# A change to a kernel

A Trainium2 kernel in Tile. Each change is traced through the code before it is run; then its result is given, and at the end why.

## The inputs

From the reference program:

~~~python
D_MODEL = 1024
BATCH = 1
SEQ = 1024
DEPTH = 1
DEC_BATCH = 8
DEC_SEQ = 1
PAST_LEN = 8192
PAGE_SIZE = 128
N_META = 16
D_MIX = D_MODEL
HG_WIDTH = D_MIX // 2
HG_HEAD_DIM = 128
HG_HEADS = HG_WIDTH // HG_HEAD_DIM
HG_CHUNK = 64
SSM_WIDTH = D_MIX - HG_WIDTH
SSM_HEAD_DIM = 64
SSM_HEADS = SSM_WIDTH // SSM_HEAD_DIM
SSM_GROUPS = 2
SSM_STATE = 128
SSM_CHUNK = 128
CONV_WIDTH = 4
CONV_DIM = SSM_WIDTH + 2 * SSM_GROUPS * SSM_STATE
D_FF = 2816
D_IN_PROJ = 4 * HG_WIDTH + SSM_WIDTH + CONV_DIM + SSM_HEADS
SPLITS = (HG_WIDTH, 2 * HG_WIDTH, 3 * HG_WIDTH, 4 * HG_WIDTH,
          4 * HG_WIDTH + SSM_WIDTH, 4 * HG_WIDTH + SSM_WIDTH + CONV_DIM)
EPS = 1e-6
kernel_name = 'hymba_hgrn2_mamba2_macaron_step'
_drawn_inputs = setup_inputs
def setup_inputs(seed: int = 0) -> dict:
    key = jax.random.key(seed)
    ks = jax.random.split(key, 32)
    f32 = jnp.float32
    def nrm(k, shape, scale):
        return scale * jax.random.normal(k, shape, f32)
    L = DEPTH
    dt0 = jnp.exp(jax.random.uniform(ks[20], (L, SSM_HEADS), f32, math.log(1e-3), math.log(1e-1)))
    return {
        'x_prompt': nrm(ks[0], (BATCH, SEQ, D_MODEL), 1.0),
        'x_sample': nrm(ks[1], (DEC_BATCH, DEC_SEQ, D_MODEL), 1.0),
        'state_hgrn': nrm(ks[2], (L, DEC_BATCH, HG_HEADS, HG_HEAD_DIM, HG_HEAD_DIM), 0.3),
        'state_ssm': nrm(ks[3], (L, DEC_BATCH, SSM_HEADS, SSM_HEAD_DIM, SSM_STATE), 0.1),
        'state_conv': nrm(ks[4], (L, DEC_BATCH, CONV_WIDTH - 1, CONV_DIM), 1.0),
        'meta_tokens': nrm(ks[5], (N_META, D_MODEL), 1.0),
        'lb_logits': nrm(ks[6], (L + 1, HG_WIDTH), 0.5),
        'norm_ffn1': 1.0 + nrm(ks[7], (L, D_MODEL), 0.02),
        'w_ffn1_gate': nrm(ks[8], (L, D_MODEL, D_FF), D_MODEL ** -0.5),
        'w_ffn1_up': nrm(ks[9], (L, D_MODEL, D_FF), D_MODEL ** -0.5),
        'w_ffn1_down': nrm(ks[10], (L, D_FF, D_MODEL), D_FF ** -0.5),
        'norm_mix': 1.0 + nrm(ks[11], (L, D_MODEL), 0.02),
        'w_in': nrm(ks[12], (L, D_MODEL, D_IN_PROJ), D_MODEL ** -0.5),
        'hg_norm': 1.0 + nrm(ks[13], (L, HG_WIDTH), 0.02),
        'conv_w': nrm(ks[14], (L, CONV_WIDTH, CONV_DIM), CONV_WIDTH ** -0.5),
        'conv_b': nrm(ks[15], (L, CONV_DIM), 0.01),
        'dt_bias': dt0 + jnp.log(-jnp.expm1(-dt0)),
        'a_log': jnp.log(jax.random.uniform(ks[21], (L, SSM_HEADS), f32, 1.0, 16.0)),
        'd_skip': 1.0 + nrm(ks[16], (L, SSM_HEADS), 0.1),
        'ssm_norm': 1.0 + nrm(ks[17], (L, SSM_WIDTH), 0.02),
        'w_out': nrm(ks[18], (L, D_MIX, D_MODEL), D_MIX ** -0.5),
        'norm_ffn2': 1.0 + nrm(ks[19], (L, D_MODEL), 0.02),
        'w_ffn2_gate': nrm(ks[22], (L, D_MODEL, D_FF), D_MODEL ** -0.5),
        'w_ffn2_up': nrm(ks[23], (L, D_MODEL, D_FF), D_MODEL ** -0.5),
        'w_ffn2_down': nrm(ks[24], (L, D_FF, D_MODEL), D_FF ** -0.5),
        'norm_final': 1.0 + nrm(ks[25], (D_MODEL,), 0.02),
    }
def setup_inputs(seed=0):
    import zlib
    import numpy as np
    out = dict(_drawn_inputs(seed))
    spreads = {}
    factors = {'norm_ffn1': 4.262,
     'hg_norm': 8.0,
     'conv_b': 4.043,
     'ssm_norm': 5.452,
     'norm_ffn2': 8.0,
     'norm_final': 2.804}
    for name, (base, spread) in spreads.items():
        noise = np.random.default_rng([zlib.crc32(name.encode()), seed]).standard_normal(out[name].shape)
        drawn = base * np.exp(spread * noise) if base else spread * noise
        out[name] = __import__('jax').numpy.asarray(drawn.astype(out[name].dtype))
    for name, factor in factors.items():
        out[name] = (out[name] * factor).astype(out[name].dtype)
    return out
~~~

## The kernel

This version passes the check below. Parts that the changes do not touch are left out, as marked.

~~~python
import math
from contextlib import ExitStack
import concourse.bass as bass
import concourse.tile as tile
from concourse import mybir
from concourse.masks import make_identity
from concourse._compat import with_exitstack
F32 = mybir.dt.float32
F32R = mybir.dt.float32r
U8 = mybir.dt.uint8
AF = mybir.ActivationFunctionType
ALU = mybir.AluOpType
PSUM = bass.MemoryType.PSUM
DRAM = bass.MemoryType.DRAM
P = 128
D = 1024
KT = D // P
NM = 16
SEQ = 1024
TP = NM + SEQ
NS = 8
T = TP + NS
DFF = 2816
EPS = 1e-6
Q = T // 4
CHUNKS = [(0, 350), (350, 350), (700, 348)]
TO = T - NM
CHUNKS_O = [(NM, 344), (NM + 344, 344), (NM + 688, 344)]
CW = 350
SW = 1056
# ... lines 31 to 36 left out
class Pack:
    def __init__(self, K, tag="s"):
        self.K = K
        self.tag = tag
        self.left = 0
    def tile(self, shape, dt=F32):
# ... lines 43 to 55 left out
class Core:
    def __init__(self, ctx, tc):
        self.nc = tc.nc
        self.tc = tc
        ent = ctx.enter_context
        self.const = ent(tc.tile_pool(name="const", bufs=1))
        self.wsp = ent(tc.tile_pool(name="wsp", bufs=6))
        self.tmp = ent(tc.tile_pool(name="tmp", bufs=2))
        self.sml = ent(tc.tile_pool(name="sml", bufs=2))
        self.mis = ent(tc.tile_pool(name="mis", bufs=4, space=PSUM))
        self.dram = ent(tc.tile_pool(name="dr", bufs=1, space=DRAM))
        self.big = ent(tc.tile_pool(name="big", bufs=1))
        self.n = 0
        self.junk = None
        self.tokens(T)
        self.banks_ = ent(ExitStack())
        self.banks(1)
    def tokens(self, n):
        self.T, self.Q = n, n // 4
# ... lines 75 to 83 left out
        c, ps = self.junk
# ... lines 85 to 89 left out
    def slot(self, tag, w=SW, dt=F32):
        t = self.big.tile([P, SW], dt, tag=tag, name=self.uid(tag), bufs=SLOTS[tag])
        return t[:, :w]
# ... lines 93 to 95 left out
    def raw(self, w=512):
# ... lines 97 to 104 left out
    def psm(self):
        return self.mis.tile([P, 512], F32, tag="mis", name=self.uid("mis"))
    def pack(self, tag="s"):
        return Pack(self, tag)
    def ws(self, dt=F32R):
        return self.wsp.tile([P, 1024], dt, tag="ws", name=self.uid("ws"))
    def weights(self, ap):
        n, c = 512 // ap.shape[-1], ap.shape[-1]
        out = []
        for part in [ap[:, b] for b in range(ap.shape[1])] if len(ap.shape) == 4 else [ap[:, k : k + n] for k in range(0, ap.shape[1], n)]:
            raw = self.raw()
# ... lines 116 to 118 left out
    def split_w(self, raw, t=None):
# ... lines 120 to 126 left out
    def mm3(self, ps, whi, wlo, xhi, xlo, first, last, more=False):
        mm = self.nc.tensor.matmul
        mm(ps, whi, xhi, start=first, stop=False, skip_group_check=more)
        mm(ps, whi, xlo, start=False, stop=False, skip_group_check=more)
        mm(ps, wlo, xhi, start=False, stop=last, skip_group_check=more)
    def rstd(self, out, ps, w, after=None):
        nc = self.nc
        if after is not None:
# ... lines 135 to 140 left out
        nc.scalar.activation(q, ps, AF.Ln, bias=self.eps)
        nc.scalar.activation(r, q, AF.Exp, scale=-0.5, bias=self.lna)
        def newton():
            nc.vector.scalar_tensor_tensor(q, r, -1.0, r, ALU.mult, ALU.mult)
            nc.vector.scalar_tensor_tensor(q, ps, EPS, q, ALU.add, ALU.mult)
            nc.vector.scalar_tensor_tensor(out, q, 3.0 * 2.0 ** (-2.0 / 3.0), r, ALU.add, ALU.mult)
        return newton
def rstd_wide(K, v, r, after):
# ... lines 149 to 151 left out
    with K.tc.issue_after(ld.ins):
        n = v.shape[1] // 2
# ... lines 154 to 160 left out
        nc.vector.scalar_tensor_tensor(r, v, 3.0 * 2.0 ** (-2.0 / 3.0), r, ALU.add, ALU.mult)
class Norm:
    def __init__(self, K, h, spread=None):
        self.K, self.h, self.spread = K, h, spread
        self.rt = {}
        self.sq = {}
        self.newton = {}
    def r(self, q):
        if self.spread:
            return self.spread.quarter(q)
        return self.rt[q // 2][:, (q % 2) * self.K.Q : (q % 2) * self.K.Q + self.K.Q]
    def add(self, k, q):
        K = self.K
        hs = self.h[k][:, q * self.K.Q : q * self.K.Q + self.K.Q]
        if q not in self.sq:
            self.sq[q] = K.t(self.K.Q)
            self.an = K.nc.scalar.activation(self.sq[q], hs, AF.Square)
        else:
            t = K.t(self.K.Q)
            self.an = K.nc.scalar.activation(t, hs, AF.Square)
            K.nc.gpsimd.tensor_add(self.sq[q], self.sq[q], t)
    def begin(self, q, table=True):
        K = self.K
        if not self.spread and q // 2 not in self.rt:
            self.rt[q // 2] = K.t(2 * self.K.Q)
        ps = K.psm()
        K.nc.tensor.matmul(ps[:, :self.K.Q], K.ones[D], self.sq[q], start=True, stop=True)
        self.newton[q] = K.rstd(self.r(q), ps[:, :self.K.Q], self.K.Q, self.an if table else None)
    def end(self, q):
        self.begin(q)
# ... lines 191 to 193 left out
    def begin_half(self, half):
        K = self.K
        nc = K.nc
        ps = [K.psm()[:, :self.K.Q] for i in range(2)]
        r, l = K.t(2 * self.K.Q), K.t(2 * self.K.Q)
        for i in range(2):
            nc.tensor.matmul(ps[i], K.ones[D], self.sq[2 * half + i], start=True, stop=True)
            nc.scalar.activation(l[:, i * self.K.Q : i * self.K.Q + self.K.Q], ps[i], AF.Ln, bias=K.eps)
        nc.scalar.activation(r, l, AF.Exp, scale=-0.5, bias=K.lna)
        def newton():
            nc.vector.scalar_tensor_tensor(l, r, -1.0, r, ALU.mult, ALU.mult)
            for i in range(2):
                li = l[:, i * self.K.Q : i * self.K.Q + self.K.Q]
                nc.vector.scalar_tensor_tensor(li, ps[i], EPS, li, ALU.add, ALU.mult)
            out = self.spread.tile()[:, half * 2 * self.K.Q : half * 2 * self.K.Q + 2 * self.K.Q]
            nc.vector.scalar_tensor_tensor(out, l, 3.0 * 2.0 ** (-2.0 / 3.0), r, ALU.add, ALU.mult)
        self.newton[half, half] = newton
class Spread:
    def __init__(self, K):
        self.K = K
        self.t = None
    def tile(self):
        if self.t is None:
            self.t = self.K.slot("u", self.K.T)
# ... lines 218 to 222 left out
def new_x(K):
    K.xhi, K.xlo = ([K.slot("u", T, F32R) for k in range(KT)] for i in range(2))
def plain_x(K, norm, wcol, q):
    cs = slice(q * K.Q, q * K.Q + K.Q)
    xn = {}
    def job(k):
        if k < KT:
            xn[k] = K.t(K.Q)
            K.nc.vector.scalar_tensor_tensor(xn[k], norm.h[k][:, cs], wcol[:, k : k + 1], norm.r(q), ALU.mult, ALU.mult)
            K.nc.scalar.copy(K.xhi[k][:, cs], xn[k])
# ... lines 233 to 235 left out
ORDER = (1, 6, 2, 5, 7, 3, 4)
class Blocks:
    def __init__(self, K, half):
        self.K, self.half = K, half
        self.b, self.op = {}, {}
    def new(self, p):
        self.b[p] = self.K.slot("u", self.K.T)
        return self.b[p]
    def scaled(self, h, wcol, ps):
        for p in ps:
            k0, n = {1: (0, 0), 7: (0, 1), 2: (4, 0), 3: (4, 1)}[p]
            q = 2 * self.half + n
            t = self.new(p)
            for k in range(4):
                self.K.nc.scalar.activation(t[:, k * self.K.Q : k * self.K.Q + self.K.Q], h[k0 + k][:, q * self.K.Q : q * self.K.Q + self.K.Q], AF.Identity, scale=wcol[:, k0 + k : k0 + k + 1])
    def sum_(self, p):
        x, y = {5: (7, 1), 6: (3, 5), 7: (3, 7), 4: (2, 6)}[p]
        x, y = self.b[x], self.b[y]
        t = self.b[p] if p == 7 else self.new(p)
        self.K.nc.vector.tensor_sub(t, x, y)
    def cast(self, p):
        hi = self.K.slot("u", self.K.T, F32R)
        self.op[p] = hi, None
        self.K.nc.scalar.copy(hi, self.b[p])
    def low(self, p):
        hi = self.op[p][0]
        lo = self.K.slot("u", self.K.T, F32R)
        self.op[p] = hi, lo
        self.K.nc.vector.tensor_sub(lo, self.b[p], hi.bitcast(F32))
def proj(K, wh, wl, evac, chunks=CHUNKS):
    for c0, w in chunks:
        ps = K.psum()[:, :w]
        for k in range(KT):
            K.mm3(ps, wh[k], wl[k], K.xhi[k][:, c0 : c0 + w], K.xlo[k][:, c0 : c0 + w], k == 0, k == KT - 1)
        evac(c0, w, ps)
def proj_first(K, units):
    for c in CHUNKS:
        for wh, wl, evac in units:
            proj(K, wh, wl, evac, (c,))
class Fill:
    def __init__(self, K, units):
        self.K = K
        self.units = units
        self.done = set()
        self.jobs, self.period, self.n = [], 1, 0
        self.steps = self.run()
    def run(self):
        K = self.K
# ... lines 284 to 286 left out
        for i, (name, _, begin, seq) in enumerate(self.units):
            weights = ahead
            evs = begin()
            ahead = load(i + 1)
            for u, (c0, w) in seq:
                wh, wl = weights[u]
                ps = K.psum()[:, :w]
                for k in range(KT):
                    K.mm3(ps, wh[k], wl[k], K.xhi[k][:, c0 : c0 + w], K.xlo[k][:, c0 : c0 + w], k == 0, k == KT - 1)
# ... lines 296 to 298 left out
            self.done.add(name)
    def __call__(self, n):
        for _ in range(n):
            next(self.steps, None)
            self.n += 1
            if self.jobs and self.n % self.period == 0:
                self.jobs.pop(0)()
# ... lines 306 to 308 left out
class Steps:
    def __init__(self):
        self.steps = []
        self.at = {}
    def before(self, i, fn):
        self.at.setdefault(max(i, 0), []).append(fn)
    def add(self, mm, post=None):
        self.steps.append((mm, post))
    def run(self):
        for i, (mm, post) in enumerate(self.steps):
            for fn in self.at.pop(i, ()):
                fn()
            mm()
            if post:
                post()
        for i in sorted(self.at):
            for fn in self.at[i]:
                fn()
class Left:
    def __init__(self, K, srcs, n):
        self.K, self.n = K, n
        self.srcs = dict(zip((1, 7, 4, 2), srcs))
        self.raw, self.w = {}, {}
    def load(self, p):
        self.raw[p] = self.K.raw(self.n * P)
        self.K.nc.sync.dma_start(self.raw[p].rearrange("p (k c) -> p k c", k=self.n), self.srcs[p])
    def sum_(self, p):
        x, y, op = {5: (7, 4, ALU.add), 6: (5, 1, ALU.subtract), 7: (1, 7, ALU.subtract), 3: (2, 6, ALU.subtract)}[p]
        if p not in self.raw:
            self.raw[p] = self.K.raw(self.n * P)
        self.K.nc.vector.tensor_tensor(self.raw[p], self.raw[x], self.raw[y], op)
    def hi(self, p):
        self.w[p] = self.K.ws()
        self.K.nc.scalar.copy(self.w[p][:, : self.n * P], self.raw[p])
    def lo(self, p):
        w, t = self.n * P, self.w[p]
        self.K.nc.vector.tensor_sub(t[:, 512 : 512 + w], self.raw[p], t[:, :w].bitcast(F32))
# ... lines 346 to 357 stand in the diff
def product(K, ps, w, op, n, first, last, more=False):
    for k in range(n):
        ks = slice(k * K.Q, k * K.Q + K.Q)
        wh, wl = (w[:, o + k * P : o + k * P + P] for o in (0, 512))
        K.mm3(ps, wh, wl, op[0][:, ks], op[1][:, ks], first and k == 0, last and k == n - 1, more)
class Unit:
    def __init__(self, K, w, ops, n, post):
        self.K, self.w, self.ops, self.n, self.post = K, w, ops, n, post
        self.ps = {}
    def bank(self, p, cs, mis):
        b = {2: 1, 3: 5, 4: 7}.get(p, p)
        if (b, cs) not in self.ps:
            K = self.K
            if len(cs) == 2:
                self.ps[b, cs] = K.psum2()[:, :, :self.K.Q]
            else:
                self.ps[b, cs] = (K.psm() if mis and b == 7 else K.psum())[:, None, :self.K.Q]
        return self.ps[b, cs]
    def step(self, S, p, c, cs, mis=False):
        def mm():
            new = p in (1, 6, 5, 7)
            b = self.bank(p, cs, mis)
            product(self.K, b[:, cs.index(c)], self.w[p], self.ops[c][p], self.n, new, True, not new)
        S.add(mm, (lambda: self.post(p, slice(cs[0], cs[-1] + 1), self.bank(p, cs, mis))) if c == cs[-1] else None)
    def both(self, S):
        for p in ORDER:
            for c in range(2):
# ... lines 385 to 391 stand in the diff
    wait = late_r > 14
    tm = {}
    left = Left(K, [wg[:, 0:4, fs], wu[:, 0:4, fs], wu[:, 4:8, fs], wg[:, 4:8, fs]], 4)
    def temp(n, cs):
        if n not in tm:
            tm[n] = halves(K.t(2 * K.Q))
        return tm[n][:, cs]
    def times_r(n, i, cs, src=None):
        t = temp(n, cs)
        nc.vector.tensor_mul(t, t if src is None else src, spread.lanes(i, cs))
        return t
    def post(p, cs, b):
        if p == 1:
            nc.scalar.copy(temp("z", cs), b)
        elif p == 6:
            nc.vector.tensor_add(temp("v", cs), b, temp("z", cs))
        elif p == 2 and (f == 0 or wait and f == 1):
            nc.scalar.copy(temp("g0", cs), b)
        elif p == 2:
            t = times_r("g0", 0, cs, b)
            nc.scalar.activation(t, t, AF.Silu)
        elif p == 5:
# ... lines 414 to 419 stand in the diff
                return
            if wait and f == 1:
# ... lines 422 to 427 stand in the diff
                return
            times_r("u0", 0, cs)
            for n in range(2):
                product_(n, cs)
    def silu(n, cs):
        t = times_r(f"g{n}", n, cs)
        nc.scalar.activation(t, t, AF.Silu)
    def product_(n, cs):
        if "h" not in tm:
# ... lines 437 to 442 stand in the diff
        return
    late = {}
    def post_first(p, cs, b):
        if p == 5:
            late[p] = b
        else:
            post(p, cs, b)
            if p == 6:
                post(5, cs, late[5])
    order = first(S, left)
    unit = Unit(K, left.w, [o.op for o in ops], 4, post_first)
    for ps_ in (order[:6], order[6:]):
        for c in range(2):
            for p in ps_:
                unit.step(S, p, c, (c,), True)
    cs = slice(0, 2)
    for i, (fn, *args) in enumerate(((silu, 0, cs), (silu, 1, cs), (times_r, "u0", 0, cs), (product_, 0, cs), (times_r, "u1", 1, cs), (product_, 1, cs))):
        S.before(s0 + late_r + i, lambda fn=fn, args=args: fn(*args))
FP = DFF // P // 2
DORDER = (1, 5, 6, 7, 3, 4, 2)
GROUPS = [(0, 4), (4, 4), (8, 3)]
class Hidden:
# ... lines 465 to 471 stand in the diff
            return hid[n // 2][0][:, n % 2 * 2 * self.K.Q : n % 2 * 2 * self.K.Q + 2 * self.K.Q]
        def val(p):
            return b[p] if p in b else block({1: 0, 12: 1, 2: 2, 3: 3}[p])
        def sub(p, x, y):
            s = {5: 0, 6: 0, 7: 1, 4: 1}[p]
            if s not in t:
                t[s] = K.slot("s", self.K.T)
            o = (p in (6, 4)) * 2 * self.K.Q
            b[p] = t[s][:, o : o + 2 * self.K.Q]
# ... lines 481 to 491 stand in the diff
        op = [{}, {}]
        def load(g, c):
            i, n = GROUPS[g]
            op[c][g] = K.slot("u", n * self.K.Q, F32R), K.slot("u", n * self.K.Q, F32R)
            K.nc.sync.dma_start(op[c][g][1].bitcast(F32), self.d[p][:, c, i : i + n].rearrange("p n t -> p (n t)"))
        def hi(g, c):
            hi, lo = op[c][g]
            K.nc.scalar.copy(hi, lo.bitcast(F32))
        def lo(g, c):
            hi, lo = op[c][g]
            K.nc.vector.tensor_sub(lo, lo.bitcast(F32), hi.bitcast(F32))
        for (g, c), l, s in zip([(g, c) for g in range(3) for c in range(2)], *at):
            S.before(l, lambda g=g, c=c: load(g, c))
            S.before(s, lambda g=g, c=c: hi(g, c))
            S.before(s + 1, lambda g=g, c=c: lo(g, c))
        return op
def down(K, S, wdv, hidden, src, h, after):
    nc = K.nc
    s0 = len(S.steps)
    hs = []
    sums, w = {}, {}
    def tiles(j):
        for _ in range(2):
            h.append(K.slot("s", K.T))
            hs.append(h[-1].rearrange("p (c n t) -> p c n t", c=2, n=2))
    def residual(o, at):
        box = []
        def load():
            box.append(K.slot("u", K.T))
            nc.sync.dma_start(box[0], src(o))
        S.before(at - 8, load)
        S.before(at, lambda: nc.vector.tensor_add(h[o], h[o], box[0]))
    for o in range(KT):
        residual(o, s0 + 74 + 5 * o)
    def pieces(p, j, g, b, tag, late=0):
        i0, n = GROUPS[g]
        raw = {}
        def load(a):
            i, o = {11: (0, 0), 12: (1, 0), 21: (0, 1), 22: (1, 1)}[a]
            raw[a] = K.raw(n * P)
            nc.sync.dma_start(raw[a].rearrange("p (k c) -> p k c", k=n), wdv[:, 2 * i0 + i : 2 * (i0 + n) : 2, (2 * j + o) * P : (2 * j + o) * P + P])
        def val(x):
            return raw[x] if x in raw else sums[j, g]
        def sum_(x, y, op):
            if p == 5:
                if (j % 2, g) == (0, 0):
                    sums["slots"] = [K.slot("u", 1024) for _ in range(3)]
                sums[j, g] = sums["slots"][g][:, j % 2 * 512 : j % 2 * 512 + n * P]
            nc.vector.tensor_tensor(raw[22] if p == 7 else sums[j, g], val(x), val(y), op)
        def hi():
            src = val({1: 11, 7: 22, 4: 22, 2: 12}.get(p, 0))
            w[p, j, g] = K.ws() if tag is None else K.slot(tag, 1024, F32R)
            nc.scalar.copy(w[p, j, g][:, : n * P], src)
            box.append(src)
        def lo():
            t = w[p, j, g]
            nc.vector.tensor_sub(t[:, 512 : 512 + n * P], box[0], t[:, : n * P].bitcast(F32))
# ... lines 549 to 551 left out
        if p in (5, 6, 7, 3):
            x, y = {5: (21, 22), 6: (0, 11), 7: (22, 0), 3: (12, 0)}[p]
            S.before(b - 9, lambda: sum_(x, y, ALU.add if p == 5 else ALU.subtract))
        S.before(b - 8 + late, hi)
        S.before(b - 7 + late, lo)
    def matmuls(p, j, g, c, op, ps):
        product(K, ps, w[p, j, g], op[c][g], GROUPS[g][1], g == 0, g == 2)
    def post(p, j, cs, b):
        if p == 1:
            tiles(j)
            for i in range(2):
                for n in range(2):
                    nc.scalar.mul(hs[2 * j + i][:, cs, n], b, 0.5)
            return
        for i, n in {5: ((0, 1), (1, 1)), 6: ((0, 1), (1, 0), (1, 1)), 7: ((1, 0), (1, 1)), 3: ((0, 1),), 4: ((1, 0),), 2: ((0, 0),)}[p]:
            t = hs[2 * j + i][:, cs, n]
            nc.vector.scalar_tensor_tensor(t, b, 0.5, t, ALU.mult, ALU.add)
        for i, n in {3: ((0, 1), (1, 1)), 4: ((1, 0),), 2: ((0, 0),)}.get(p, ()):
            if then:
                for c in range(cs.start, cs.stop):
                    then(2 * j + i, 2 * c + n)
    for a, p in enumerate(DORDER):
        b = s0 + 24 * a
        if a == 0:
            at = [b + k for k in (-14, -11, -11, -9, -9, -7)], [b + k for k in (-8, -7, -6, -5, -4, -2)]
        else:
            at = [b - 22 + 3 * m for m in range(6)], [b - 16 + 3 * m for m in range(6)]
        op = hidden.load(S, p, at)
        if a < 6:
            for j in range(KT // 2):
                box = []
                for g in range(3):
                    pieces(p, j, g, b + 6 * j + 2 * g, None)
                    for c in range(2):
                        def mm(p=p, j=j, g=g, c=c, op=op, box=box):
                            if not box:
                                box.append(K.psum2()[:, :, :K.Q])
                            matmuls(p, j, g, c, op, box[0][:, c])
                        S.add(mm, (lambda p=p, j=j, box=box: post(p, j, slice(0, 2), box[0])) if (g, c) == (2, 1) else None)
        else:
            S.before(b, lambda: K.banks(1))
            then = after(S, h, b - 48 + 24, b + 12, b + 24)
            for j in range(KT // 2):
                for g in range(3):
                    pieces(p, j, g, b + 3 * j + g, None if j < 2 else "u", (0, 0, 1, 2, 3, 4)[3 * j + g] if j < 2 else 0)
            for c in range(2):
                for j in range(KT // 2):
                    box = []
                    for g in range(3):
                        def mm(p=p, j=j, g=g, c=c, op=op, box=box):
                            if not box:
                                box.append(K.psum()[:, :K.Q])
                            matmuls(p, j, g, c, op, box[0])
                        S.add(mm, (lambda p=p, j=j, c=c, box=box: post(p, j, slice(c, c + 1), box[0][:, None])) if g == 2 else None)
def ffn(K, wg, wu, wd, ops, spread, src, first, after, late_r):
    NF = DFF // P
    wgv = wg.rearrange("(k p) c -> p k c", p=P)
    wuv = wu.rearrange("(k p) c -> p k c", p=P)
    wdv = wd.rearrange("(f p) c -> p f c", p=P)
    E = mybir.EngineType
    with K.tc.manual_schedule(engines={E.PE, E.DVE, E.Activation, E.SP}):
# ... lines 613 to 625 stand in the diff
    return h
def constants(K, a):
    nc = K.nc
    cst = K.const
    K.ident = cst.tile([P, P], F32, name="ident")
    make_identity(nc, K.ident)
    K.ones = {}
    for n in (1, D):
        K.ones[n] = cst.tile([P, P], F32, name=f"ones{n}")
        nc.vector.memset(K.ones[n], 1.0 / n)
    K.eps = cst.tile([P, 1], F32, name="eps")
    nc.vector.memset(K.eps, EPS)
    K.lna = cst.tile([P, 1], F32, name="lna")
    nc.vector.memset(K.lna, -math.log(2.0) / 3.0)
def parameters(K, a):
    nc = K.nc
    rows = {"norm_mix": 8, "norm_ffn2": 8, "conv_w": 32, "conv_b": 8, "hg_norm": 4, "ssm_norm": 4, "lb_logits": 8}
    off = {}
    n = 8
    prm = K.t(2 * P)
    nc.scalar.dma_start(prm[:8, P : 2 * P], a["norm_ffn1"].rearrange("l (k p) -> (l k) p", p=P))
    for name, r in rows.items():
        off[name] = (n, r)
        nc.gpsimd.dma_start(prm[n - 8 : n - 8 + r, :P], a[name].rearrange("l (k p) -> (l k) p" if len(a[name].shape) == 2 else "l j (k p) -> (l j k) p", p=P))
        n += r
    first = K.const.tile([P, 8], F32, name="col1")
    K.col = K.const.tile([P, n - 8], F32, name="col")
    K.pc = {name: K.col[:, o - 8 : o - 8 + r] for name, (o, r) in off.items()}
    K.pc["norm_ffn1"] = first
    def columns(dst, src):
        m = src.shape[0]
        ps = K.psm()
        nc.tensor.transpose(ps[:, :m], src, K.ident[:m, :m])
        nc.vector.tensor_copy(dst, ps[:, :m])
    return lambda: columns(first, prm[:8, P : 2 * P]), lambda: columns(K.col, prm[: n - 8, :P])
def constants_mix(K, a):
    nc = K.nc
    cst = K.const
    K.st, K.st0 = K.pack(), K.pack("u")
    K.tri = cst.tile([P, P], F32, name="tri")
    nc.gpsimd.affine_select(K.tri, K.ones[1], pattern=[[1, P]], compare_op=ALU.is_ge, fill=0.0, base=0, channel_multiplier=-1)
    K.mid = cst.tile([P, 32], U8, name="mid")
    for r in range(0, P, 32):
        nc.gpsimd.tensor_copy(K.mid[r : r + 32], K.ident[r : r + 32, r : r + 32])
    K.mask = {}
# ... lines 671 to 674 left out
        on = K.ones[1][:, :64].rearrange("p (b i) -> p b i", i=m)
        nc.gpsimd.affine_select(fv, on, pattern=[[-2 * m, nb], [0, m]], compare_op=ALU.is_ge, fill=0.0, base=0, channel_multiplier=1)
# ... lines 677 to 680 left out
        K.mask[m] = u
# ... lines 682 to 689 left out
    K.lb = cst.tile([P, 4], F32, name="lb")
    K.oml = cst.tile([P, 4], F32, name="oml")
    nc.vector.tensor_mul(K.lb, e[:, 0:4], e[:, 8:12])
    nc.vector.tensor_scalar(K.oml, K.lb, -1.0, 1.0, ALU.mult, ALU.add)
    K.dtb = K.st.tile([P, 8])
    nc.sync.dma_start(K.dtb, a["dt_bias"].to_broadcast([P, 8]))
    K.an = K.st.tile([P, 8])
# ... lines 697 to 699 left out
    K.dcol = K.st.tile([P, 4])
    for hf in range(2):
        nc.sync.dma_start(K.dcol[64 * hf : 64 * hf + 64, :], a["d_skip"].rearrange("l (j f) -> f l j", f=2)[hf].to_broadcast([64, 4]))
    K.sel16 = cst.tile([16, 8], F32, name="sel16")
# ... lines 704 to 711 left out
class Input:
    def __init__(self, K, a, wcol, ops, spread):
        self.K, self.wcol, self.ops, self.spread = K, wcol, ops, spread
        self.a = a
        self.raw = {}
        self.x = {}
        self.tiles = [(2 * Q * c + t0, min(P, 2 * Q - t0)) for c in range(2) for t0 in range(0, 2 * Q, P)]
        self.st = K.sml.tile([P, 3, 10], F32, tag="st0", name="st0", bufs=1)
        K.nc.vector.memset(self.st, 1.0)
        self.d = K.dram.tile([D, T], F32, name="xT")
    def load(self, *tiles):
        a = self.a
        parts = [(0, NM, a["meta_tokens"]), (NM, TP, a["x_prompt"][0]), (TP, T, a["x_sample"].rearrange("b s d -> (b s) d"))]
        for i in tiles:
            t0, n = self.tiles[i]
            self.x[i] = self.K.slot("s" if n == P else "u", w=D)[:n]
            for p0, p1, src in parts:
                r0, r1 = max(t0, p0), min(t0 + n, p1)
                if r0 < r1:
                    self.K.nc.sync.dma_start(self.x[i][r0 - t0 : r1 - t0], src[r0 - p0 : r1 - p0])
    def place(self, i):
        K = self.K
        t0, n = self.tiles[i]
        m = 4 if n == P else 8
        ps = {}
        for b in range(0, KT, m):
            ps[b] = K.psm()
            for k in range(m):
                K.nc.tensor.transpose(ps[b][:, k * n : k * n + n], self.x[i][:, (b + k) * P : (b + k + 1) * P], K.ident[:n, :n])
        def parts(b):
            src = ps[4 * b // m * m].rearrange("p (k t) -> p k t", t=n) if n == P else ps[0][:, : KT * n].rearrange("p (k t) -> p k t", t=n)[:, 4 * b : 4 * b + 4]
            for q in range(4):
                c0, c1 = max(t0, q * Q), min(t0 + n, q * Q + Q)
                if c0 < c1:
                    yield q, slice(c0 - q * Q, c1 - q * Q), src[:, :, c0 - t0 : c1 - t0]
        def scaled(b):
            for q, cs, src in parts(b):
                w = self.wcol[:, 4 * b : 4 * b + 4, None].broadcast_to([P, 4, cs.stop - cs.start])
                K.nc.vector.tensor_tensor(self.block(b, q)[:, :, cs], src, w, ALU.mult)
        def raw(b):
            for q, cs, src in parts(b):
                K.nc.scalar.copy(self.raw_block(b, q)[:, :, cs], src)
        return scaled, raw
    def place_k(self, k):
        K = self.K
        ps = K.psm()
        for i in range(4):
            K.nc.tensor.transpose(ps[:, i * P : i * P + P], self.x[5 + i][:, k * P : k * P + P], K.ident)
        for q, c0, c1 in ((2, 0, Q), (3, Q, 4 * P)):
            K.nc.scalar.activation(self.block(k // 4, q)[:, k % 4, : c1 - c0], ps[:, c0:c1], AF.Identity, scale=self.wcol[:, k : k + 1])
            K.nc.scalar.copy(self.raw_block(k // 4, q)[:, k % 4, : c1 - c0], ps[:, c0:c1])
    def block(self, b, q):
        o = self.ops[q // 2]
        p = {(0, 0): 1, (0, 1): 7, (1, 0): 2, (1, 1): 3}[b, q % 2]
        if p not in o.b:
            o.new(p)
        return o.b[p].rearrange("p (k t) -> p k t", k=4)
    def raw_block(self, b, q):
        if (b, q) not in self.raw:
            self.raw[b, q] = self.K.slot("u", T).rearrange("p (k t) -> p k t", k=4)
        return self.raw[b, q]
    def square(self, i):
        n = self.tiles[i][1]
        self.K.nc.scalar.activation(self.x[i], self.x[i], AF.Square, accum_out=self.st[:n, 0, i : i + 1])
    def store(self, half, bs=(0, 1)):
        dv = self.d.rearrange("(b k p) t -> b p k t", p=P, b=2)
        for q in (2 * half, 2 * half + 1):
            for b in bs:
                self.K.nc.sync.dma_start(dv[b][:, :, q * Q : q * Q + Q], self.raw[b, q])
    def rms(self):
        K = self.K
        token_rstd(K, *(self.st[:, j] for j in range(3)))
        self.diag = K.slot("u", T)
        for i, (t0, n) in enumerate(self.tiles):
            K.nc.scalar.activation(self.diag[:, t0 : t0 + n], K.ident[:, :n], AF.Identity, scale=self.st[:, 1, i : i + 1])
    def spread_r(self, q):
        K = self.K
        ps = K.psm()[:, :Q]
        K.nc.tensor.matmul(ps, K.ones[1], self.diag[:, q * Q : q * Q + Q], start=True, stop=True)
        K.nc.scalar.copy(self.spread.quarter(q), ps)
# ... lines 792 to 794 left out
def token_sqrt(K, v, r):
    K.nc.vector.tensor_scalar(v, v, 1.0 / D, EPS, ALU.mult, ALU.add)
    K.nc.scalar.activation(r, v, AF.Sqrt)
def token_newton(K, v, r, q):
# ... lines 799 to 802 left out
    nc.vector.tensor_scalar(q, q, -0.5, 1.5, ALU.mult, ALU.add)
    nc.vector.tensor_mul(r, r, q)
def ssm_project(K, a, o):
# ... lines 806 to 811 left out
    nc.scalar.copy(wd[:, :, 0:8], rw)
    nc.vector.tensor_sub(wd[:, :, 8:16], rw, wd[:, :, 0:8].bitcast(F32))
    dtT = K.slot("u", w=T)[:16]
    def proj_dt(c):
        c0, w = CHUNKS[c]
        ps = K.psum()
# ... lines 818 to 820 left out
        nc.scalar.copy(dtT[:, c0 : c0 + w], ps[:16, :w])
    sc = K.slot("u", w=D)[:24]
    nc.sync.dma_start(sc, a["state_conv"].rearrange("l b j c -> (l b j) c"))
    ps = K.psm()
# ... lines 825 to 828 left out
    K.xs = []
    def unit(k):
        rt = K.slot("u", w=T + 3)
        nc.gpsimd.memset(rt[:, 0:3], 0.0)
        left = [3]
        def ev(c0, w, ps):
            nc.scalar.copy(rt[:, 3 + c0 : 3 + c0 + w], ps)
            left[0] -= 1
            if left[0] == 0:
# ... lines 838 to 857 left out
    proj_first(K, [unit(k) for k in range(3)])
# ... lines 859 to 863 left out
def ssm_decay(K, dtT):
    nc = K.nc
    ps = K.psm()
# ... lines 867 to 870 left out
        return (K.st if name in ("dt", "dta", "cum", "wdec", "ecl") else K.st0).tile([P, 80])
    K.dt = small("dt")
# ... lines 873 to 895 left out
    K.da = da
# ... lines 897 to 901 left out
    K.cum = small("cum")
# ... lines 903 to 905 left out
    last = small("last")
    nc.vector.tensor_copy(last[:, 0:72], pc_[:, 128:200])
    K.wdec = small("wdec")
# ... lines 909 to 912 left out
    K.ecl = small("ecl")
# ... lines 914 to 918 left out
    K.cumd = K.dram.tile([72, P], F32, name="cumd")
# ... lines 920 to 933 left out
        cs = slice(t0, t0 + n)
# ... lines 935 to 964 left out
        cs = slice(t0, t0 + n)
# ... lines 966 to 971 left out
        py = K.psm()
# ... lines 973 to 976 left out
        ps = K.psm()
# ... lines 978 to 1005 left out
    K.y = xs
def ssm_samples(K, a, o, fill):
# ... lines 1008 to 1041 left out
    def update(b):
        sb = K.raw().rearrange("p (j n) -> p j n", j=4)
        rw = K.raw()
        rows = rw.rearrange("p (i n) -> p i n", i=4)
        nc.sync.dma_start(sb, sv[0, b])
        nc.sync.dma_start(rw, bd[b : b + 1, :].to_broadcast([P, 512]))
        for j in range(4):
            up = K.t(P)
            nc.scalar.activation(up, rows[:, j // 2], AF.Identity, scale=dx[:, j, b : b + 1])
            nc.vector.scalar_tensor_tensor(sb[:, j], sb[:, j], dec[:, j, b : b + 1], up, ALU.mult, ALU.add)
        state[b] = sb, rows
# ... lines 1053 to 1067 left out
def ssm_gate(K, a, g):
    nc = K.nc
    wv = a["w_in"][0].rearrange("(k p) c -> p k c", p=P)
    def begin():
        def evac(y):
            def ev(c0, w, ps):
                t = K.t(w)
                nc.scalar.activation(t, ps, AF.Silu)
                nc.vector.tensor_mul(y[:, c0 : c0 + w], y[:, c0 : c0 + w], t)
            return ev
        return [evac(K.y[2 * g + i]) for i in range(2)]
# ... lines 1079 to 1088 left out
        cs = slice(c0 - NM, c0 - NM + w)
        ps = K.psm()[:, :w]
# ... lines 1091 to 1095 left out
def hgrn_unit(K, a, hd, x, u, later=None):
# ... lines 1097 to 1100 left out
    first = NM if x == "g" else 0
# ... lines 1102 to 1105 left out
        nc.scalar.activation(k, src, AF.Sigmoid, scale=-1.0)
# ... lines 1107 to 1114 left out
    def begin():
        u[x] = K.slot("u", w=T - first)
        if x == "q":
            nc.gpsimd.memset(u[x][:, :NM], 0.0)
        if x == "f":
            u["k"] = K.slot("u", w=T)
        if later is not None:
            cs = slice(NM if x == "q" else 0, T - first)
            later.append(lambda: act(cs, u[x][:, cs]))
        return [ev]
    return f"{x}{hd}", [wv[:, :, col : col + P]], begin, [(0, c) for c in (CHUNKS_O if x in "qg" else CHUNKS)]
def hgrn_scan(K, a, o, hd, u, fill):
# ... lines 1127 to 1129 left out
        return K.sml.tile([r, w], F32, tag=tag, name=K.uid(tag), bufs=1)
# ... lines 1131 to 1133 left out
    for half in range(2):
        ps = K.psm()
# ... lines 1136 to 1139 left out
    ps = K.psm()
# ... lines 1141 to 1147 left out
    for i, src in enumerate((q, f, kg)):
# ... lines 1149 to 1165 left out
    p8 = small("p8", 16, 16)
# ... lines 1167 to 1173 left out
    ps = K.psm()
# ... lines 1175 to 1179 left out
    def diagonal(ps=ps):
# ... lines 1181 to 1184 left out
    for li, m in enumerate(LEVELS):
        nb = 64 // m
        w = TP if m < 16 else 1024
        ps = K.psm()
# ... lines 1189 to 1197 left out
        else:
# ... lines 1199 to 1203 left out
            def copy(m=m, nb=nb, ps=ps):
                pvm = pd.rearrange("p c (b s i) -> p c b s i", s=2, i=m)[:, :, :, 1]
                nc.vector.copy_predicated(pvm, K.mask[m].rearrange("p (b i) -> p b i", i=m)[:, None].broadcast_to([P, 8, nb, m]), ps[:, :P].rearrange("p (c b i) -> p c b i", c=8, i=m))
                if m == 16:
                    for r in range(0, P, 32):
                        nc.scalar.copy(pv[r : r + 32, :, r : r + 32], pd[r : r + 32])
# ... lines 1210 to 1222 left out
        fn = fp.tile([P, n])
# ... lines 1224 to 1227 left out
        for copy in copies:
# ... lines 1229 to 1235 left out
    for half in range(2):
        ps = K.psm()
# ... lines 1238 to 1241 left out
    ps = K.psm()
# ... lines 1243 to 1265 left out
    for half in range(2):
# ... lines 1267 to 1285 left out
    for ps, c0, w in pieces:
        cs = slice(c0, c0 + w)
# ... lines 1288 to 1290 left out
    for ps, c0, w in pieces:
        cs = slice(c0, c0 + w)
# ... lines 1293 to 1297 left out
def out_proj(K, a, h, part, ops, half, after=None):
    wv = a["w_out"][0].rearrange("(b s k p) c -> s p b k c", p=P, s=2, b=2)[part]
    for u in range(4):
        wh, wl = K.weights(wv[:, :, :, u * 256 : (u + 1) * 256])
        for ot in (2 * u, 2 * u + 1):
            os_ = slice((ot % 2) * P, (ot % 2) * P + P)
            for q in (2 * half, 2 * half + 1):
                cs = slice(q * K.Q, q * K.Q + K.Q)
                ps = K.psum()[:, :K.Q]
                for k in range(4):
                    hi, lo = ops[k]
# ... lines 1309 to 1315 left out
class Final:
    def __init__(self, K, o, h, nf, i):
        self.K, self.o, self.h, self.nf, self.i = K, o, h, nf, i
        self.t0, self.n = P * i, min(P, self.K.T - P * i)
    def begin(self):
        K, n = self.K, self.n
        self.st = K.sml.tile([P, 4], F32, tag="ssq", name=K.uid("ssq"))
        self.yt = K.slot("u", D)
        self.ps = []
        for b in range(2):
            ps = K.psm()
            for k in range(4):
                K.nc.tensor.transpose(ps[:n, k * P : (k + 1) * P], self.h[4 * b + k][:, self.t0 : self.t0 + n], K.ident)
            K.nc.scalar.activation(self.yt[:n, 512 * b : 512 * b + 512], ps[:n], AF.Square, accum_out=self.st[:n, b : b + 1])
            self.ps.append(ps)
# ... lines 1331 to 1341 left out
class LastFinal:
    def __init__(self, K, o, h, nf, tiles):
        self.K, self.o, self.h, self.nf, self.tiles = K, o, h, nf, tiles
# ... lines 1345 to 1348 left out
    def first(self):
        K = self.K
# ... lines 1351 to 1359 left out
        K, st = self.K, self.st
        self.ps = [K.psum(), K.psum(), K.psm()]
# ... lines 1362 to 1369 left out
        K, st = self.K, self.st
# ... lines 1371 to 1381 left out
def body(ctx, tc, a, o):
    nc = tc.nc
    K = Core(ctx, tc)
# ... lines 1385 to 1388 left out
    ops = [Blocks(K, i) for i in range(2)]
    spread = Spread(K)
    x = Input(K, a, wn1, ops, spread)
    def before(S, i, *fns):
        for fn in fns:
            S.before(i, (lambda fn=fn: fn[0](*fn[1:])))
    def first1(S, w):
# ... lines 1396 to 1405 left out
        for i in range(2):
            scaled, raw = x.place(i)
# ... lines 1408 to 1439 left out
        def tail():
            scaled, raw = x.place(9)
# ... lines 1442 to 1462 left out
    def after1(S, h, e3, e0, e1):
# ... lines 1464 to 1466 left out
        jobs = []
# ... lines 1468 to 1497 left out
    def split_spilled(i):
        hi, lo = K.slot("u", TO, F32R), K.slot("u", TO, F32R)
# ... lines 1500 to 1506 left out
    order = "q0 f0 v0 g0 q1 f1 v1 g1 z0 q2 f2 v2 g2 q3 f3 v3 z1 g3".split()
    raw = ("q0", "f0", "g0", "q1")
    K.y = K.xs[0:4]
    fill = Fill(K, [ssm_gate(K, a, int(n[1])) if n[0] == "z" else hgrn_unit(K, a, int(n[1]), n[0], us[int(n[1])], later if n in raw else None) for n in order])
    kept, opa = [], []
    with K.tc.manual_schedule(engines={mybir.EngineType.PE}):
        ssm_scan(K, a, o, fill)
        fill.until("g0")
        for fn in later[:3]:
            fn()
        jobs = ssm_samples(K, a, o, fill)
# ... lines 1518 to 1558 left out
    for t in kept:
        hi, lo = K.slot("u", TO, F32R), K.slot("u", TO, F32R)
# ... lines 1561 to 1628 left out
    def after3(S, h, e3, e0, e1):
# ... lines 1630 to 1634 left out
        for i, at in ((3, e3 + 6), (7, e3 + 11), (8, e3 + 16), (0, e0 + 1), (1, e0 + 3), (2, e0 + 5)):
# ... lines 1636 to 1639 left out
        last = LastFinal(K, o, h, nf, (4, 5, 6))
# ... lines 1641 to 1671 left out
    for i, (name, shape) in enumerate(_OUTS):
# ... lines 1673 to 1677 left out
~~~

## The check

Each version is built for the chip and then run in the instruction-level simulator with its race detector on. The run must end, and the outputs must be finite and agree with the reference within bounds. A version can fail by a data race, a semaphore race, a deadlock, NaN or inf, wrong values, a read of memory that it has not written, or a refusal by the build. The simulator fills memory that was never written with NaN and refuses most reads of bytes that still belong to an earlier tile. Tile gives a tile its slot at its first write; tiles of one tag take their slots in the order in which the code first writes them, while other ready work may be reordered; a deadlock over slots is found when the kernel is built.

## Change 1, to the kernel above

~~~diff
--- before.py
+++ after.py
@@ -346,12 +346,14 @@
     def split(self, p):
         self.hi(p)
         self.lo(p)
-    def plan(self, S, s0, late, sums):
+    def plan(self, S, s0, late, sums, order=ORDER, last=0):
+        n = len(order)
+        his = [2 * i - 4 + late + last * (i == n - 1) for i in range(n)]
         for ps, ds, fn in (
             ((1, 7, 4, 2), (-11, -11, -10, -10), self.load),
             ((5, 6, 7, 3), [d + sums for d in (-7, -7, -6, -5)], self.sum_),
-            (ORDER, [2 * i - 4 + late for i in range(7)], self.hi),
-            (ORDER, [2 * i - 3 + late for i in range(7)], self.lo),
+            (order, his, self.hi),
+            (order, [d + 1 for d in his], self.lo),
         ):
             for p, d in zip(ps, ds):
                 S.before(s0 + d, lambda p=p, fn=fn: fn(p))
@@ -385,7 +387,100 @@
                 self.step(S, p, c, (0, 1))
 def halves(t):
     return t.rearrange("p (c t) -> p c t", c=2)
-def pair(K, S, wg, wu, f, ops, spread, hid, late_r, first=None):
+ORDER6 = (1, 6, 2, 5, 7, 4)
+class Inner:
+    def __init__(self, K, ops, op=None):
+        self.K, self.ops = K, ops
+        self.op = {} if op is None else op
+        self.raw, self.w, self.ps = {}, {}, {}
+        self.then, self.out = {}, {}
+    def next(self):
+        return Inner(self.K, self.ops, self.op)
+    def half(self, c, h):
+        n = 2 * self.K.Q
+        return tuple(x[:, h * n : h * n + n] for x in self.ops[c].op[3])
+    def operands(self):
+        K, nc = self.K, self.K.nc
+        n = 2 * K.Q
+        t = K.slot("u", K.T)
+        a, b, d = t[:, :n], t[:, n : 2 * n], K.slot("s", K.T)[:, :n]
+        self.op.update({1: self.half(0, 0), 2: self.half(0, 1), 3: self.half(1, 1), 4: self.half(1, 0)})
+        def whole(t, c, h):
+            hi, lo = self.half(c, h)
+            nc.vector.tensor_add(t, hi.bitcast(F32), lo.bitcast(F32))
+        def cast(p, src):
+            if p not in self.op:
+                o = K.slot("s", K.T, F32R)
+                self.op[p] = o[:, :n], o[:, n : 2 * n]
+            nc.scalar.copy(self.op[p][0], src)
+        def low(p, src):
+            nc.vector.tensor_sub(self.op[p][1], src, self.op[p][0].bitcast(F32))
+        sub = nc.vector.tensor_sub
+        return [
+            lambda: whole(a, 1, 0), lambda: whole(b, 0, 0), lambda: sub(b, a, b), lambda: cast(5, b), lambda: low(5, b),
+            lambda: whole(d, 1, 1), lambda: sub(b, d, b), lambda: cast(6, b), lambda: low(6, b),
+            lambda: sub(a, d, a), lambda: cast(7, a), lambda: low(7, a),
+            lambda: whole(d, 0, 1), lambda: sub(b, d, b),
+        ], [lambda: cast(4, b), lambda: low(4, b)]
+    def begin(self, S, s0):
+        K, nc = self.K, self.K.nc
+        f, g = self.raw.pop(0), self.raw.pop(1)
+        tmp = K.slot("u", K.T)
+        s = tmp[:, :512]
+        self.z, self.v = (tmp[:, 512 + i * K.Q : 512 + i * K.Q + K.Q] for i in range(2))
+        def sums():
+            nc.vector.tensor_add(s[:, :256], g[:, :256], g[:, 256:])
+            nc.vector.tensor_sub(s[:, 256:], s[:, :256], f[:, :256])
+        def sum7():
+            nc.vector.tensor_sub(g[:, :256], f[:, :256], g[:, :256])
+        def sum3():
+            nc.vector.tensor_sub(f[:, 256:], f[:, 256:], s[:, 256:])
+        def hi(i, src):
+            self.w[i] = K.ws()
+            nc.scalar.copy(self.w[i][:, : src.shape[1]], src)
+        def lo(i, src):
+            w = src.shape[1]
+            nc.vector.tensor_sub(self.w[i][:, 512 : 512 + w], src, self.w[i][:, :w].bitcast(F32))
+        for at, fn, *args in (
+            (2, sums), (3, sum7), (5, hi, 0, f), (6, lo, 0, f), (6, sum3), (6, hi, 1, s), (7, lo, 1, s),
+            (7, hi, 2, g), (8, lo, 2, g), (9, hi, 3, f[:, 256:]), (10, lo, 3, f[:, 256:]),
+        ):
+            S.before(s0 + at, lambda fn=fn, args=args: fn(*args))
+    def step(self, S, *ps):
+        def mm():
+            for p in ps:
+                self.product(p)
+                self.post(p)
+        S.add(mm)
+    def product(self, p):
+        K = self.K
+        b = {2: 1, 3: 5, 4: 7}.get(p, p)
+        new = b == p
+        if new:
+            self.ps[b] = K.psm()[:, : K.Q]
+        i, o = {1: (0, 0), 2: (0, 256), 5: (1, 0), 6: (1, 256), 7: (2, 0), 4: (2, 256), 3: (3, 0)}[p]
+        w, (hi, lo) = self.w[i], self.op[p]
+        for k in range(2):
+            wh, wl = (w[:, x + k * P : x + k * P + P] for x in (o, 512 + o))
+            ks = slice(k * K.Q, k * K.Q + K.Q)
+            K.mm3(self.ps[b], wh, wl, hi[:, ks], lo[:, ks], new and k == 0, k == 1, not new)
+    def post(self, p):
+        nc = self.K.nc
+        add = nc.vector.tensor_add
+        z, v, x, y = self.z, self.v, self.out[0](), self.out[1]()
+        ps = self.ps[{2: 1, 3: 5, 4: 7}.get(p, p)]
+        if p == 1:
+            nc.scalar.copy(z, ps)
+        elif p == 6:
+            add(v, ps, z)
+            add(y, y, v[:, None, :].broadcast_to([P, 2, self.K.Q]))
+            add(x[:, 1], x[:, 1], v)
+        elif p == 5:
+            add(y[:, 1], ps, y[:, 1])
+        else:
+            t = {7: y[:, 1], 2: x[:, 0], 3: x[:, 1], 4: y[:, 0]}[p]
+            add(t, ps, t)
+def pair(K, S, wg, wu, f, ops, spread, hid, late_r, first=None, inner=None):
     nc = K.nc
     fs = slice(f * P, f * P + P)
     s0 = len(S.steps)
@@ -414,6 +509,8 @@
             nc.vector.tensor_add(temp("x", cs), b, temp("v", cs))
         elif p == 7:
             nc.vector.tensor_add(temp("u1", cs), b, temp("x", cs))
+            if inner:
+                times_r("u1", 1, cs)
         elif p == 3:
             nc.vector.tensor_add(temp("g1", cs), b, temp("v", cs))
             if f == 0:
@@ -422,6 +519,12 @@
                 silu(0, cs)
             silu(1, cs)
             times_r("u1", 1, cs)
+        elif inner:
+            t = temp("v", cs)
+            nc.vector.tensor_add(t, b, t)
+            tm["u0"] = tm["v"]
+            times_r("u0", 0, cs)
+            product_(0, cs)
         else:
             nc.vector.tensor_add(temp("u0", cs), b, temp("v", cs))
             if f == 0:
@@ -437,6 +540,37 @@
             tm["h"] = True
             hid.append(K.slot("s", K.T))
         nc.vector.tensor_mul(halves(hid[0][:, n * 2 * K.Q : n * 2 * K.Q + 2 * K.Q])[:, cs], temp(f"g{n}", cs), temp(f"u{n}", cs))
+    if inner:
+        i = f % 2
+        left.plan(S, s0, 0, 0, ORDER6, 2 * i)
+        unit = Unit(K, left.w, [o.op for o in ops], 4, post)
+        def both(*ps):
+            for p in ps:
+                for c in range(2):
+                    unit.step(S, p, c, (0, 1))
+        def keep():
+            inner.raw[i] = left.raw[3]
+        cs = slice(0, 2)
+        def gate():
+            tm["g1"] = tm["x"]
+            silu(1, cs)
+        S.before(s0 - 4, keep)
+        inner.then[i] = (gate, lambda: product_(1, cs))
+        inner.out[i] = lambda: temp("x", cs)
+        if i == 0:
+            both(*ORDER6)
+            return
+        S.before(s0 + 1, lambda: inner.begin(S, s0))
+        both(1, 6, 2, 5, 7)
+        inner.step(S, 1, 6)
+        inner.step(S, 5, 7)
+        both(4)
+        inner.step(S, 2, 3)
+        inner.step(S, 4)
+        e = len(S.steps)
+        for at, fn in enumerate((inner.then[0][0], inner.then[1][0], inner.then[0][1], inner.then[1][1])):
+            S.before(e + at, fn)
+        return
     if not first:
         left.plan(S, s0, int(f == 1), 3 * int(f == 1))
         Unit(K, left.w, [o.op for o in ops], 4, post).both(S)
@@ -465,7 +599,7 @@
     def __init__(self, K):
         self.K = K
         self.d = {p: K.dram.tile([P, 2, FP, self.K.Q], F32, name=K.uid("hd")) for p in ORDER}
-    def jobs(self, S, i, hid, e0, e1):
+    def jobs(self, S, i, hid, e0, e1, inner):
         K = self.K
         t, b = {}, {}
         def block(n):
@@ -481,11 +615,11 @@
             K.nc.vector.tensor_sub(b[p], val(x), val(y))
         def store(p):
             K.nc.sync.dma_start(self.d[p][:, :, i, :], halves(val(p)))
-        ks = (1, 3, 5) if i < FP - 1 else (1, 2, 3)
-        for at, args in zip((e0 + 1, *(e1 + k for k in ks)), ((5, 12, 1), (6, 3, 5), (7, 3, 12), (4, 2, 6))):
+        ats = (e0 + 1, e1 + 1, e1 + 3, e1 + 5) if not inner else (e1 + 4, e1 + 5, e1 + 7, e1 + 9) if i < FP - 1 else (e1 + 4, e1 + 5, e1 + 6, e1 + 7)
+        for at, args in zip(ats, ((5, 12, 1), (6, 3, 5), (7, 3, 12), (4, 2, 6))):
             S.before(at, lambda args=args: sub(*args))
             S.before(at + 2, lambda p=args[0]: store(p))
-        for at, p in ((e0 + 2, 1), (e1 + 1, 3), (e1 + 2, 2)):
+        for at, p in ((e0 + 2, 1), (e1 + (5 if inner else 1), 3), (e1 + 2, 2)):
             S.before(at, lambda p=p: store(p))
     def load(self, S, p, at):
         K = self.K
@@ -613,13 +747,23 @@
         S = Steps()
         S.before(14, lambda: K.banks(2))
         hidden = Hidden(K)
+        inner = Inner(K, ops)
         for i in range(NF // 2):
             hid, e = [], []
+            rec = inner.next() if i >= 2 else None
+            if i == 1:
+                def operands(s0=len(S.steps)):
+                    made, late = inner.operands()
+                    for n, fn in enumerate(made):
+                        S.before(s0 + 5 + 2 * n + n // 4, fn)
+                    for n, fn in enumerate(late):
+                        S.before(s0 + 36 + 2 * n, fn)
+                S.before(len(S.steps) + 4, operands)
             for f in (2 * i, 2 * i + 1):
                 hid.append([])
-                pair(K, S, wgv, wuv, f, ops, spread, hid[-1], late_r, first if f == 0 else None)
+                pair(K, S, wgv, wuv, f, ops, spread, hid[-1], late_r, first if f == 0 else None, rec)
                 e.append(len(S.steps))
-            hidden.jobs(S, i, hid, *([late_r + 6, max(late_r + 7, e[1])] if i == 0 else e))
+            hidden.jobs(S, i, hid, *([late_r + 6, max(late_r + 7, e[1])] if i == 0 else e), rec)
         h = []
         down(K, S, wdv, hidden, src, h, after)
         S.run()
~~~

### Trace

1. The hunks, in order.
 - `Left.plan`: takes `order` and `last`. Defaults give n=7 and the old `2*i-4+late`.
 - `ORDER6`, `Inner`: outer product 3 of an f pair becomes a nested seven-product scheme. It touches one "u" slot and four "s" slots for operands, one "u" slot `tmp` per pair, four `ws` tiles, and four `mis` banks.
 - `pair`/`post`: reuses temps `x` as `g1` and `v` as `u0`, scales `u1` early, and uses 12 steps for an even f and 16 for an odd f.
 - `Hidden.jobs`: later steps for subtractions and for store 3.
 - `ffn`: inner is used from i=2; operand preparation starts during i=1.

2. Is the left side right? `f` is raw[3] of the even f (A11, A12) and `g` that of the odd f (A21, A22).
 - `sums` gives s=[A21+A22, S1-A11] = [S1, S2]; `sum7` gives A11-A21 = S3; `sum3` gives A12-S2 = S4.
 - `hi 0` (step 5) and `lo 0` (6) need the old A12. `(6, lo, 0, f)` is listed before `(6, sum3)`, and `Steps` keeps append order. `hi 2` at 7 follows `sum7` at 3.
 - The map in `product` selects A11, A12, S1, S2, S3, A22, S4 for 1, 2, 5, 6, 7, 4, 3, with lo at 512+o. It matches.

3. Is the right side right? a=B12, b=B11; b=B12-B11 (op 5); d=B22, b=B22-b (op 6); a=B22-B12 (op 7); d=B21, b=B21-b (op 4, the negative of the usual T4). `half` cuts at 524=2Q, so k steps of 262 stay inside. The outputs:
 - x0 = P1+P2 (bank 1 accumulates both).
 - x1 = v + (P5+P3), with v=P6+P1.
 - y0 = v + (P7+P4); y1 = v+P5+P7.
 These are the right identities, with P4's sign absorbed by op 4. The outer identity holds as well: the old code formed g1 from bank 5 (P5+P3) plus v, and x already holds P5+v, so x plus the inner result is g1.

4. Is x changed before `u1` reads it? `post(7)` adds bank 7 and x at odd step 9; the first inner add into x comes after step 10, on the same engine with Tile's dependency. `u0` is v plus bank 7 with 7 and 4 accumulated, as before. `gate` renames x only at e (even f) and e+1 (odd f), after all inner posts.

5. Does op 4 overwrite live data? `op[4]` aliases the B12 half of `ops[1].op[3]`. With i=1 starting at s0, f=3's product 3 ends at s0+14+11 = s0+25, and `whole(a, 1, 0)` reads at s0+5. `cast(4, b)` is at s0+36, `low` at s0+38, and the first use is after s0+50. No later outer product 3 exists. Closed.

6. PSUM. The inner takes four `psm` tiles (1, 6, 5, 7), and `mis` has bufs=4, each padded to a bank. `start` is set only for the new bank at k=0; products 2, 3 and 4 follow without it, so they add where bits are set, as the Trainium skill's PSUM page states. The reads in between (`z` by ScalarE, VectorE adds) are ordered by Tile's bank dependencies. Outer banks: 1 and 6, then 5 and 7 use two two-bank tiles; 5 is now freed earlier.

7. `ws`, six slots, odd f. Hi writes: outer 7 at 4, inner 0, 1, 2 at 5, 6, 7, outer 4 at 8, inner 3 at 9. At 9 the live ones are outer 7, i0, i1, i2, outer 4, i3: six. Next f's first is at 12, after outer 7 and i1 are finished.
 The last f is tighter, since down's hi falls at e-8, e-6, e-4, e-2, that is steps 8, 10, 12, 14.
 - Step 9: i3 is seventh; it waits for outer 7, whose last matmul is step 9 and needs nothing later from ScalarE.
 - Step 10: d1 waits for i1, used by inner 6 and 5. ScalarE's `copy(z, ps)` stands behind d1. Products 1, 6, 5 use different `mis` banks, so TensorE reaches 5 without z.
 - Step 12: d2 waits for outer 4 at step 13; product 4 needs only VectorE's `post(7)`, already issued.
 - Step 14: d3 waits for i0, freed by product 2; bank 1's reader z is already past.
 Stalls only; no cycle.

8. Raw tiles. The kept raw[3] lengthens a lifetime; the pool size is left out. Peak for an even f: at step 5, after `lo(7)`, live are raw 4, raw 3, four loads of the odd f, and its new 5 and 6: eight. At step 7 `lo(4)` is registered before the next sum 3, so eight again. Is eight available? In the passing code f=1 has late=1: at its step 7 raw 3 (lo at 8) and raw 4 (lo at 10) live with f=2's four loads and two sums, also eight. If each raw tile is its own slot, that count is proven by the passing kernel. In the odd f the peak is seven (3e, 3o, 4, four loads).

9. "s" slots. Down keeps eight `h` tiles, so at least eight exist. During i=1: op5 (s0+11), hid2 (13), t0 (15), d (16), op6 (20), op7 and hid3 (27), t1 (31): eight, while i=0's four drain by about s0+7 if `late_r + 7` is at most 28. d is freed at s0+34 and i=1's stores issue by s0+35, before hid4 at about s0+39. For i>=2, 3+4 are held and stores end at e1+11; the next hid is an eighth. In down, t0 at e+4, h0, h1 after step 5, t1 at e+6, h2, h3 after step 11 (last store at e+9): at most eight, since op5..7 are dead. Closed.

10. "u" slots. 28 operand slots plus `spread` plus one: operand scratch ends at s0+38 and `tmp` is first written at odd step 2 (s0+42), so they do not coincide. Thirty are needed. `Blocks.low` needs the last b, its hi and its new lo together with the rest, about the same number. The size is left out; no printed line shows it short.

11. Temps. The even f keeps x and u1; the odd f adds z, v, g0, x, u1, with z dead after post 6: peak six. f=0 already holds four temps through part of f=1's posts. No growth is evident.

12. `jobs`. Block 1 and block 3 are complete at e+2 and e+3; sub 5 is at e1+4, sub 6 and store 3 at e1+5. Store 1 at e0+2 reads the n=0 half, written by `product_(0, cs)` after outer 4. Down's load of group 2 of d[1] starts at e-9 = e0+7, after that store; group 2 of d[5] loads at e+14, after the e1+6 store.

13. Operand legality: each new add has at most one PSUM input; outputs in F32R come from ScalarE copies and VectorE subtractions, the pattern `Blocks` uses; tmp spans 512+2*262=1036, inside 1048.

14. Weighing: algebra, aliasing, bank use and `ws` all close. The riskiest access is `cast(4, b)` into the live outer operand's half, closed by f=3's product 3 ending at s0+25 against s0+36. The remaining doubt is the unseen slot sizes and the added rounding of one more nesting level, which the three-term fp32r products keep small. The forecast is a pass.

Verdict before the run: it passes the check (chance of passing: 80 in 100).

### Result

The version passed the check. It also gave the right result on a Trainium2 chip.

## Why change 1 passed

A near version deadlocked:

~~~text
DeadlockException: Deadlock detected!
Tile p8_1540_12096 (needed by I-12097, InstMemset from kernel.py::1308) is waiting for a slot of tag 'p8' of pool 'sml' (bufs=1); all of that tag's slots are held by p8_1382_10925.
Tile r_274_1873 (needed by I-1874, InstTensorTensor from kernel.py::339) is waiting for a slot of tag 'r' of pool 'tmp' (bufs=8); all of that tag's slots are held by r_214_1380, r_239_1596, r_254_1754, r_255_1756, r_258_1775, r_259_1777, r_266_1830, r_267_1832.
If the tiles on a line above must be live at the same time, raise bufs= for their tag or give some of them another tag.
  line 1815, in kernel: with _tile.TileContext(nc) as tc:
~~~

From that version to this one:

~~~diff
--- before.py
+++ after.py
@@ -390,8 +390,11 @@
 ORDER6 = (1, 6, 2, 5, 7, 4)
 class Inner:
-    def __init__(self, K, ops):
+    def __init__(self, K, ops, op=None):
         self.K, self.ops = K, ops
+        self.op = {} if op is None else op
         self.raw, self.w, self.ps = {}, {}, {}
         self.then, self.out = {}, {}
+    def next(self):
+        return Inner(self.K, self.ops, self.op)
     def half(self, c, h):
         n = 2 * self.K.Q
@@ -402,5 +405,5 @@
         t = K.slot("u", K.T)
         a, b, d = t[:, :n], t[:, n : 2 * n], K.slot("s", K.T)[:, :n]
-        self.op = {1: self.half(0, 0), 2: self.half(0, 1), 3: self.half(1, 1), 4: self.half(1, 0)}
+        self.op.update({1: self.half(0, 0), 2: self.half(0, 1), 3: self.half(1, 1), 4: self.half(1, 0)})
         def whole(t, c, h):
             hi, lo = self.half(c, h)
@@ -558,5 +561,5 @@
             both(*ORDER6)
             return
-        S.before(s0 + 2, lambda: inner.begin(S, s0))
+        S.before(s0 + 1, lambda: inner.begin(S, s0))
         both(1, 6, 2, 5, 7)
         inner.step(S, 1, 6)
@@ -748,5 +751,5 @@
         for i in range(NF // 2):
             hid, e = [], []
-            rec = inner if i >= 2 else None
+            rec = inner.next() if i >= 2 else None
             if i == 1:
                 def operands(s0=len(S.steps)):
~~~

The change could most easily have broken in its scheduling. `Steps.run` does `for fn in self.at.pop(i, ())`, so a function running at step i that calls `S.before(i, ...)` opens a new list under i. That list runs only in the tail loop `for i in sorted(self.at)`, after every step. The earliest entry of `inner.begin` is `(2, sums)`, at s0+2. `S.before(s0 + 1, lambda: inner.begin(S, s0))` registers it one step ahead, so `sums` runs on time.

The near version called `begin` at s0+2, so `sums` fell to the tail, although it reads `f` and `g`, the kept `raw[3]` tiles. VectorE is under `manual_schedule`, so these two tiles cannot be released until every VectorE instruction written before the tail has run.

The message names tag 'r' with bufs=8, and `Left.sum_` waiting for r_274_1873. Likely r_214_1380 and r_239_1596 are `f` and `g`, and the other six are the next f's four loads and sums 5 and 6, with sum 3 the blocked request. The message does not say which is which. The 'p8' line is likely downstream. The other differing lines give each pair its own `Inner`: `pair` sets `inner.out[i]` for every pair before `S.run()`, so one shared object would have kept only the last pair's. That is a second fault of the near version, which the message does not report.

In the passing version the last read of `f` is `lo 3` at s0+10, and the next sum 3 comes at s0+11. The deciding rule comes from the code of `Steps`; the slot count comes from the message.

The trace in hindsight. The forecast was right, but the trace never tested the nested `S.before` inside `begin`; it took `sums` at step 2 for granted. Step 8 came nearest: its peak of eight raw tiles recounts, and the message's bufs=8 settles the size it left open.

Step 4 is false in "the first inner add into x comes after step 10": `post(6)` runs inside step 10's own `mm`. The order after `post(7)` at step 9 still holds. The other printed counts recount, step 9's drain apart.

Steps 9 to 11 rested on left-out sizes ("s", "u", temps), and step 9's drain "by about s0+7" on an unprinted `late_r`; the pass settles that they suffice. Step 8 did not count down's raw loads.

To carry over. When a scheduled callback registers further callbacks during the run, check that its earliest new key is strictly later than the step it runs at, and see which tiles a postponed callback would keep alive.
